# A change to a kernel

A Trainium2 kernel in raw Bass. Each change is traced through the code before it is run; then its result is given, and at the end why.

## The inputs

From the reference program:

~~~python
D_MODEL = 2048
BATCH = 1
SEQ = 256
DEPTH = 2
F32 = jnp.float32
ALPHA = (2.0 * DEPTH) ** 0.25
BETA = (8.0 * DEPTH) ** -0.25
RWKV_HEAD_DIM = 64
RWKV_DIM = D_MODEL // 2
RWKV_HEADS = RWKV_DIM // RWKV_HEAD_DIM
DECAY_LORA = 96
ICL_LORA = 96
GATE_LORA = 256
W_DECAY_SCALE = 0.606531
RWKV_GN_EPS = 64e-5
RWKV_SHIFT_COLS = 3 * RWKV_DIM + DECAY_LORA + ICL_LORA + GATE_LORA
GLA_HEADS = 4
GLA_VDIM = D_MODEL // 2
GLA_KDIM = GLA_VDIM // 2
GLA_DK = GLA_KDIM // GLA_HEADS
GLA_DV = GLA_VDIM // GLA_HEADS
GLA_GATE_LORA = 16
GLA_GATE_NORMALIZER = 16.0
GLA_CHUNK = 64
AB_IN = RWKV_SHIFT_COLS + 2 * GLA_KDIM + GLA_VDIM + GLA_GATE_LORA + GLA_VDIM
AB_OUT = RWKV_DIM + GLA_VDIM
DIFF_HEAD_DIM = 64
DIFF_V_DIM = 2 * DIFF_HEAD_DIM
DIFF_HEADS = D_MODEL // DIFF_V_DIM
DIFF_Q_DIM = DIFF_HEADS * 2 * DIFF_HEAD_DIM
DIFF_VDIM_TOT = DIFF_HEADS * DIFF_V_DIM
Q_BLOCK = 128
ROPE_THETA = 10000.0
D_FF = -(-(8 * D_MODEL) // (3 * 256)) * 256
N_EVEN = (DEPTH + 1) // 2
~~~

The reference program's inputs, by name, type and shape:

~~~text
x: float32 [1, 256, 2048]
c: float32 [1, 2048]
ada_w: float32 [2, 2, 2048, 6144]
ada_b: float32 [2, 2, 6144]
ln_g: float32 [2, 2, 2048]
ln_b: float32 [2, 2, 2048]
ffn_w_in: float32 [2, 2048, 11264]
ffn_w_out: float32 [2, 5632, 2048]
ab_w_in: float32 [1, 2048, 6608]
ab_w_out: float32 [1, 2048, 2048]
rwkv_mu: float32 [1, 3520]
rwkv_w0: float32 [1, 2, 1024]
rwkv_w_up: float32 [1, 2, 96, 1024]
rwkv_a0: float32 [1, 1024]
rwkv_a_up: float32 [1, 96, 1024]
rwkv_g_up: float32 [1, 256, 1024]
rwkv_k_k: float32 [1, 1024]
rwkv_k_a: float32 [1, 1024]
rwkv_r_k: float32 [1, 16, 64]
rwkv_gn_g: float32 [1, 1024]
rwkv_gn_b: float32 [1, 1024]
gla_gate_up: float32 [1, 2, 16, 512]
gla_gate_b: float32 [1, 2, 512]
gla_norm_g: float32 [1, 256]
diff_w_in: float32 [1, 2048, 6144]
diff_w_out: float32 [1, 2048, 2048]
diff_lambda: float32 [1, 4, 64]
diff_subln_g: float32 [1, 128]
~~~

## The kernel

This version passes the check below. Parts that the changes do not touch are left out, as marked.

~~~python
from contextlib import ExitStack
import numpy as np
import concourse.bass as bass
from concourse import mybir
ALU = mybir.AluOpType
ACT = mybir.ActivationFunctionType
F32 = mybir.dt.float32
F32R = mybir.dt.float32r
AX_X = mybir.AxisListType.X
P = 128
D = 2048
SEQ = 256
NT = SEQ // P
KT = D // P
W = 512
UK = 4
# ... lines 17 to 20 left out
PAIRS = RW // P
# ... lines 22 to 27 left out
GH = 4
# ... lines 29 to 35 left out
Z = Z_OG + GH * DV
ABC = -(-Z // W)
# ... lines 38 to 50 left out
T_ADA = 247
T_N = T_ADA + 192
TABS = (0, 128, 247, 343, 439)
C_ID, C_ONES, C_HEADS, C_SCORE, C_GLA, C_LEVEL, C_RESET, C_COS, C_SIN = (
# ... lines 55 to 58 left out
def constants():
# ... lines 60 to 70 left out
    for d in range(2):
        for lv in range(LEVELS):
            b = 1 << lv
            row, col = (p % CH)[:, None], np.arange(CH)[None, :]
            if d != (lv > 0):
                row, col = CH - 1 - row, CH - 1 - col
# ... lines 77 to 88 left out
def build_trunk(nc, x_in, c_in, ada_w, ada_b, ln_g, ln_b, ffn_w_in, ffn_w_out, ab_w_in, ab_w_out,
# ... lines 90 to 92 left out
    with ExitStack() as ctx:
        def sb(name, shape, dt=F32, stack=ctx):
            return stack.enter_context(nc.sbuf_tensor("s_" + name, shape, dt))
        def sem(name):
            return ctx.enter_context(nc.semaphore(name))
        cst = sb("cst", [P, C_N])
        tab = sb("tab", [P, T_N])
        ada = sb("ada", [P, 4, 48])
        silu_c = sb("silu_c", [P, KT])
# ... lines 102 to 107 left out
        adaw = sb("adaw", [P, 2, D])
        wide = sb("wide", [P, D])
# ... lines 110 to 155 left out
        R_GB = sb("R_GB", [P, 2, NU, P], stack=r2)
# ... lines 157 to 203 left out
        R_GA = rawf[:, 3 * NU * P:6 * NU * P].rearrange("p (b u n) -> p b u n", b=3, n=P)
# ... lines 205 to 210 left out
            "p d (c j) -> p d c j", j=CH + 2)[:, :, :, 0:CH]
        pa = ctx.enter_context(nc.psum_tensor("pa", [P, 2, W], F32))
# ... lines 213 to 219 stand in the diff
        G_att, G_kdt, G_out, G_turn = py[:, 0], pa[:, 0], (py[:, 1], pb[:, 0]), pb[:, 1]
        G_kv = {(0, 0): pt[:, 0, 0:DV], (0, 2): pt[:, 0, DV:2 * DV], (0, 1): pt[:, 1, 0:DV], (1, 3): pt[:, 1, DV:2 * DV],
                (1, 2): pa[:, 0, 0:DV], (1, 1): pa[:, 1, 0:DV]}
        ident = cst[:, C_ID:C_ID + P]
        ones = cst[:, C_ONES:C_ONES + P]
# ... lines 225 to 235 left out
        ada_flat = ada[:].rearrange("p a b -> p (a b)")
# ... lines 237 to 246 left out
        OUT_UNITS = ((0, 0), (0, 1), (0, 2), (1, 0), (1, 1), (1, 2), (0, 3), (1, 3),
                     (2, 0), (2, 1), (2, 2), (2, 3), (3, 0), (3, 1), (3, 2), (3, 3))
        OUT_GATE, OUT_LOAD = 53, 53
        def head_cols(j, h):
            at = BLOCKS.index((j, h // 4)) * W + h % 4 * P
            return slice(at, at + P)
        def pair_cols(j, m):
# ... lines 254 to 276 stand in the diff
        x_in_sem = sem("x_in_sem")
        tab_turned = sem("tab_turned")
# ... lines 279 to 284 left out
        wide_in = [sem(f"wide_in{s}") for s in range(2)]
        ada_step = sem("ada_step")
        fold_ready = sem("fold_ready")
        ada_cols = sem("ada_cols")
        ada_out = sem("ada_out")
# ... lines 290 to 294 left out
        in_done = sem("in_done")
        z0_out = sem("z0_out")
# ... lines 297 to 304 stand in the diff
        lora_mixed = sem("lora_mixed")
        lora_ready = sem("lora_ready")
# ... lines 307 to 348 left out
        head_done = sem("head_done")
# ... lines 350 to 420 left out
        block = ctx.enter_context(nc.Block())
        cond = ada_w.rearrange("a b (s i p) (j w) -> (a b) j s p i w", p=P, i=UK, w=W)
        quarters = ada_w.rearrange("a b (k p) (c n) -> (a b) p k c n", p=P, c=3)
        parts = ada_w.rearrange("a b (k p) (c n) -> (a b) c k p n", p=P, c=3)
        def load_unit(sp, c, s, src, width=W, first=False):
            if not first:
                sp.wait_ge(lo_done, c * 4 + s + 1)
            sp.dma_start(raw[:, s, :, 0:width], src).then_inc(raw_in[s], 16)
# ... lines 429 to 463 stand in the diff
            act.activation(wh[:, s % 2, :, 0:width], raw[:, s, :, 0:width], ACT.Copy).then_inc(hi_done, 1)
        def low(dve, c, s, width=W):
# ... lines 466 to 468 left out
        def low_first(dve, c, half):
            k = slice(2 * half, 2 * half + 2)
            dve.wait_ge(hi_done, c * 4 + 1)
            dve.tensor_tensor(wl[:, 0, k], raw[:, 0, k], wh[:, 0, k].bitcast(F32),
                              ALU.subtract).then_inc(lo_done if half else lo_first, 1)
        def load_first(sp, j, s, src):
            if not (isinstance(j, int) and j == 0):
                sp.wait_ge(ada_step, j * 17 + (4 * s - 12))
            sp.dma_start(raw[:, s], src).then_inc(raw_in[s], 16)
        def cond_unit(dve, j, s):
            for k in range(UK * s, UK * s + UK):
# ... lines 480 to 482 left out
                if k < 2:
                    dve.wait_ge(ada_step, j * 17 + 1)
                    dve.tensor_scalar(acc[:, k % 2], raw[:, s, i], silu_c[:, k:k + 1], None,
                                      ALU.mult).then_inc(ada_step, 1)
                else:
                    dve.wait_ge(ada_step, j * 17 + k)
                    dve.scalar_tensor_tensor(acc[:, k % 2], raw[:, s, i], silu_c[:, k:k + 1],
                                             acc[:, k % 2], ALU.mult, ALU.add).then_inc(ada_step, 1)
        def cond_sum(dve, j, first=False):
            dve.wait_ge(ada_step, j * 17 + 17)
            if not first:
                dve.wait_ge(ada_cols, j)
# ... lines 495 to 501 stand in the diff
                dve.tensor_scalar(wide[:], frm, silu_c[:, 0:1], None, ALU.mult).then_inc(ada_step, 1)
            else:
# ... lines 504 to 528 stand in the diff
            def quarter(tile):
                return tile.rearrange("p (a t) -> p a t", a=2)[:, :, QK * s:QK * s + QK]
# ... lines 531 to 556 stand in the diff
            dve.wait_ge(ada_step, g * 16 + (PART_STEPS + 16))
            dve.transpose(gate_bc[:], wide[:])
# ... lines 559 to 561 left out
        def diff_fold_turn(dve, g, half):
            dve.wait_ge(ada_step, g * 16 + (PART_STEPS + 16))
            dve.transpose(qkv[:, half, 5 * D // 2:3 * D], wide[:, half * D // 2:(half + 1) * D // 2])
# ... lines 565 to 570 left out
        def fold_cols(pe, g, n, bank=None):
            bank = pt[:, 1] if bank is None else bank
            pe.wait_ge(fold_ready, n)
            pe.wait_ge(ada_out, g + FIRST_JOBS)
            pe.matmul(bank[:, 0:64], cst[:, C_FOLD:C_FOLD + P], folded[:], start=True, stop=True).then_inc(ada_cols, 1)
        def fold_store(dve, g, bank=None):
            bank = pt[:, 1] if bank is None else bank
            dve.wait_ge(ada_cols, g + (FIRST_JOBS + 1))
# ... lines 579 to 582 left out
            ins.then_inc(ada_out, 1)
        def cond_cols(pe, j, first=False, bank=None):
            pe.wait_ge(ada_step, j * 17 + 18)
            if not first:
                pe.wait_ge(ada_out, j)
# ... lines 588 to 591 left out
            mm.then_inc(ada_cols, 1)
        def cond_store(dve, j, bank=None):
            bank = pt[:, 1] if bank is None else bank
            at = JOBS[j] * 4
            dve.wait_ge(ada_cols, j + 1)
            dve.tensor_tensor(ada_flat[:, at:at + 4], bank[:, 0:4], tab[:, T_ADA + at:T_ADA + at + 4],
                              ALU.add).then_inc(ada_out, 1)
        def multiply(pe, c, s, lhs, bank, width=W, start=True, stop=True, tile0=None, k0=None,
# ... lines 600 to 603 left out
            for i in range(NT):
                if free is not None:
                    pe.wait_ge(free[0], free[1] * 2 + 1 + i)
                for k in range(UK):
# ... lines 608 to 613 left out
                    kk = (k0 if k0 is not None else UK * s) + k
# ... lines 615 to 654 left out
        def turn_act(act, call, c, groups=range(0, 8)):
            shift = small[:, 16:32] if call else ada[:, 0, 0:16]
            for g in groups:
# ... lines 658 to 664 left out
                src = turn_bank(call, g)[:, 1, 0:SEQ]
# ... lines 666 to 687 left out
        def turn_dve(dve, call, c, part=None):
            shift = small[:, 16:32] if call else ada[:, 0, 0:16]
            def normal(q):
                if q == 0:
                    dve.wait_ge(end_rstd, call)
                cols = slice(q * W, (q + 1) * W)
# ... lines 694 to 736 left out
        def split_act(act, call):
            for g in range(KT // 2):
                act.activation(hth[:, 2 * g:2 * g + 2], xf[:, 2 * g:2 * g + 2], ACT.Copy).then_inc(split_hi, 1)
        def split_dve(dve, call):
            for g in range(KT // 2):
                dve.wait_ge(split_hi, call * 8 + g + 1)
                dve.tensor_tensor(htl[:, 2 * g:2 * g + 2], xf[:, 2 * g:2 * g + 2],
# ... lines 744 to 751 stand in the diff
                pe.wait_ge(gate_out, n * 4)
            elif n * 4 + g >= 2:
                pe.wait_ge(gate_out, n * 4 + g - 1)
            for m in range(4):
                k = 32 + 4 * g + m
                mm = pe.matmul(bank[:, m * P:(m + 1) * P], ada[:, n, k:k + 1].to_broadcast((P, P)), ident,
                               start=True, stop=True)
            mm.then_inc(gate_mm, 1)
        def gate_act(act, n, g, bank):
            act.wait_ge(gate_mm, n * 4 + g + 1)
            act.activation(gate_bc[:, g * W:(g + 1) * W], bank, ACT.Copy, bias=1.0).then_inc(gate_out, 1)
# ... lines 763 to 769 left out
        def end_block(dve, n, q):
            cols = slice(q * W, (q + 1) * W)
# ... lines 772 to 784 left out
        def end_last(dve, i, bank, free, scale):
            cols = slice(3 * W, 4 * W)
            dve.tensor_tensor(ysum[:, i, cols], bank, gate_bc[:, cols], ALU.mult).then_inc(free, 1)
            dve.drain()
            dve.scalar_tensor_tensor(xt[:, i, cols], xt[:, i, cols], scale, ysum[:, i, cols], ALU.mult, ALU.add)
            dve.drain()
            dve.bn_stats(stats[:, i, 3], xt[:, i, cols])
        def end_dve(dve, n):
            dve.drain()
            for i in range(NT):
                dve.bn_aggr(small[:, 88 + 2 * i:90 + 2 * i], stats[:, i].rearrange("p c s -> p (c s)"))
            dve.drain()
# ... lines 797 to 805 stand in the diff
            pool.wait_ge(end_var, n + 1)
            pool.tensor_tensor(small[:, 38:40], small[:, 34:36], small[:, 95:96].to_broadcast((P, NT)),
                               ALU.pow).then_inc(end_rstd, 1)
        def end_pool(pool, n, between=None):
            pool.wait_ge(ln_in, n * 32 + 32)
            quarters = [(i, slice(q * W, (q + 1) * W)) for q in range(4) for i in range(NT)]
            for m, (i, cols) in enumerate(quarters):
# ... lines 813 to 820 left out
            if between is not None:
                for i, cols in quarters[4:8]:
                    pool.tensor_tensor(xt[:, i, cols], xt[:, i, cols], lnb[:, cols], ALU.add)
                pool.drain().then_inc(x_partly, 1)
                between()
                quarters = quarters[0:4]
            for i, cols in quarters:
                pool.tensor_tensor(xt[:, i, cols], xt[:, i, cols], lnb[:, cols], ALU.add)
            pool.drain().then_inc(x_scaled, 1)
        def out_sp(sp, c0, wv, first=0):
# ... lines 831 to 841 stand in the diff
                for s in range(4):
                    if q or s >= ahead:
                        high(act, c0 + q, s)
                    if q and s == 0:
                        act.wait_ge(pa_done, n0 + q)
                        act.activation(ysum[:, 0, (q - 1) * W:q * W], pa[:, 0], ACT.Copy).then_inc(pa_free, 1)
                        act.wait_ge(unit_done, (c0 + q) * 4 + 2)
                        act.activation(ysum[:, 1, (q - 1) * W:q * W], pa[:, 1], ACT.Copy).then_inc(pa_free, 1)
# ... lines 850 to 852 left out
        def out_dve(dve, c0, n0, n, ahead=0):
            for q in range(4):
                for s in range(4):
                    if q or s >= ahead:
                        low(dve, c0 + q, s)
                    if q and s == 2:
                        if n == 0:
# ... lines 860 to 867 stand in the diff
            end_last(dve, 1, pa[:, 1], pa_free, ALPHA)
        def out_pe(pe, c0, n0, n, ready=None, last=None):
            def between(q, s):
                if last is not None and q == 0 and s == 0:
                    last()
                if last is not None and q == 0 and s == 2:
                    pe.wait_ge(head_done, GH)
# ... lines 875 to 918 left out
        def ffn_act(act, c0, f, n_pa, n):
            def gate_up(c, g, first=False):
# ... lines 921 to 926 left out
                act.activation(gu[:, 0], pa[:, 0], ACT.Silu).then_inc(pa_free, 1)
                high(act, c + 1, 1)
                act.wait_ge(unit_done, c * 4 + 6)
                act.activation(gu[:, 1], pa[:, 1], ACT.Silu).then_inc(pa_free, 1)
                high(act, c + 1, 2)
                high(act, c + 1, 3)
            def turned(g, to=guh):
                act.wait_ge(gu_turned, g + 1)
                act.activation(to[:, 0:2].rearrange("p k t -> p (k t)"), pt[:, 0], ACT.Copy)
                act.activation(to[:, 2:4].rearrange("p k t -> p (k t)"), pb[:, 0], ACT.Copy).then_inc(guh_ready, 1)
# ... lines 937 to 957 left out
        def ffn_dve(dve, c0, f, u0, n_end, p0):
# ... lines 959 to 1033 left out
            cols = slice(3 * W, 4 * W)
# ... lines 1035 to 1044 left out
        def ffn_pe(pe, c0, f, u0, n, p0):
# ... lines 1046 to 1070 left out
            def last(q):
                if q == 0:
                    turn(f + FG - 1)
                if q == 2:
                    pe.wait_ge(ada_out, FIRST_JOBS + (10 if f else 7))
# ... lines 1076 to 1120 left out
        def _(sp):
            sp.dma_start(cst[:], consts).then_inc(const_in, 16)
            sp.wait_ge(rows_zero, 1)
            for col, src in vectors():
                tile = max(i for i in range(4) if TABS[i] <= col)
                r = col - TABS[tile]
                sp.dma_start(rows[r:r + src.shape[0], tile, 0:src.shape[1]], src).then_inc(rows_in, 16)
            for j, job in enumerate(JOBS):
# ... lines 1129 to 1131 left out
                    sp.dma_start(xt[:], x_in[0].rearrange("(i p) d -> p i d", p=P)).then_inc(x_in_sem, 16)
            for q in range(FIRST_UNITS):
                c, s = block_of(q)
# ... lines 1135 to 1148 stand in the diff
                load_unit(sp, 13, s, ab_wo[s, :, :, 0:W])
            out_sp(sp, 13, ab_wo, first=1)
            ffn_sp(sp, C_FFN0, 0, 48, 5)
            dw = diff_w_in[0].rearrange("(s i p) n -> s p i n", p=P, i=UK)
            for u in range(48):
                j, g = BLOCKS[u // 4]
                load_unit(sp, u // 4 + C_DIFF, u % 4, dw[u % 4, :, :, j * D + g * W:j * D + (g + 1) * W])
                if u - 3 in PART_AT:
# ... lines 1157 to 1161 left out
                    sp.wait_ge(ada_step, 128 + k + (PART_STEPS - 1))
                    sp.dma_start(A_part[k % 2], parts[3, 1, k]).then_inc(wide_in[k % 2], 16)
# ... lines 1164 to 1168 left out
            for half in range(2):
                for i in range(NT):
                    sp.wait_ge(out_ready, 2 * half + i + 1)
                    cols = slice(half * D // 2, (half + 1) * D // 2)
                    sp.dma_start(out_v[:, i, cols], xt[:, i, cols]).then_inc(out_sem, 16)
            sp.wait_ge(out_sem, 64)
        @block.gpsimd
        def _(pool):
            pool.memset(rows[:], 0.0).then_inc(rows_zero, 1)
            pool.wait_ge(unit_done, 2 + 4 * ABC)
# ... lines 1179 to 1190 left out
            def gla_norm(h):
# ... lines 1192 to 1196 left out
                pool.tensor_tensor(small[:, 32:34], small[:, 28:30], half_neg.to_broadcast((P, NT)), ALU.pow).then_inc(g_rstd, 1)
# ... lines 1198 to 1234 left out
        def _(act):
# ... lines 1236 to 1288 left out
            def z_own(m):
                for j in range(3):
                    src = P1[:, j * SEQ:(j + 1) * SEQ] if j < 2 else P2[:, 0:SEQ]
# ... lines 1292 to 1346 left out
            def last_w(t):
                act.wait_ge(w_done, t + 1)
                act.activation(flat(R_WF), L2, ACT.Copy).then_inc(wf_ready, 1)
            def chain_x(c, i):
                act.wait_ge(x_done, 4 * c + i + 1)
                act.activation(flat(R_X), C1[:, 0:2 * CH], ACT.Copy).then_inc(xs_ready, 1)
            def chain_u(c, i):
                act.wait_ge(u_done, 4 * c + i + 1)
                act.activation(R_U[:, i:NU - i:NU - 1 - 2 * i], C1[:, 2 * CH:4 * CH].rearrange("p (d n) -> p d n", n=CH),
                               ACT.Copy, scale=-1.0).then_inc(u_ready, 1)
            def output(c):
# ... lines 1358 to 1360 left out
                act.activation(flat(R_y), C1[:, SEQ:W], ACT.Copy).then_inc(y_ready, 1)
            def gla_gate_act():
                act.wait_ge(gg_turned, 1)
                act.activation(L_gg[0:GLORA], P1[0:GLORA, 0:SEQ], ACT.Copy).then_inc(gg_ready, 1)
# ... lines 1365 to 1371 left out
            def gla_qk(h):
# ... lines 1373 to 1375 left out
                act.activation(L_qk[:, h].rearrange("p j t -> p (j t)"), G_qk[h], ACT.Copy).then_inc(g_qk, 1)
            def gla_exps(h):
                act.wait_ge(g_logs, h // 2 + 1)
                act.wait_ge(g_logit, GH)
# ... lines 1380 to 1387 left out
            def gla_kdt(h):
                act.wait_ge(g_kdt_done, h + 1)
                act.activation(L_kdt[:, h % 2].rearrange("p d i n -> p (d i n)"), G_kdt, ACT.Copy).then_inc(g_kdt, 1)
# ... lines 1391 to 1398 left out
            def gla_head(h):
# ... lines 1400 to 1403 left out
                ins.then_inc(head_done, 1)
            def split_high(g):
                if g >= 4:
                    act.wait_ge(head_done, g - 3)
                elif g == 0:
                    act.wait_ge(tail_done, PAIRS)
                act.activation(hth[:, 2 * g:2 * g + 2], xf[:, 2 * g:2 * g + 2], ACT.Copy).then_inc(split_hi, 1)
# ... lines 1411 to 1413 left out
            for t in range(-2, PAIRS + 1):
                c, n, m = t - 1, t + 1, t + 2
                lev, chain, front = 0 <= t < PAIRS, 0 <= c < PAIRS, 0 <= n < PAIRS
                if chain:
# ... lines 1418 to 1423 stand in the diff
                    gla_qk(2)
                if chain:
# ... lines 1426 to 1544 left out
            def out_evicted(q, i):
                last = max(o for o in range(16) if OUT_UNITS[o][0] == q)
# ... lines 1547 to 1581 left out
            def high_group(g):
                act.wait_ge(at_scaled, 2 * g + 2)
                b = BLOCKS.index((1, g))
                src = qkv[:, :, b * W:(b + 1) * W].rearrange("p i (j t) -> p j i t", t=P)
# ... lines 1586 to 1627 left out
        def _(dve):
            dve.sem_inc(lo_done, 4)
            dve.sem_inc(ada_step, 1)
# ... lines 1631 to 1647 left out
            def summed(q):
                c = block_of(q)[0]
                cols = slice(c * W, c * W + width_of(c))
                dve.wait_ge(unit_done, q + 3)
                dve.wait_ge(z1_out, min(q - ABC + 1, ABC))
                dve.tensor_tensor(z[:, 1, cols], z[:, 1, cols], (pa, pb)[q % 2][:, 1, 0:width_of(c)],
                                  ALU.add).then_inc(z1_summed, 1)
            for q in range(FIRST_UNITS):
                s, m = divmod(q, ABC)
                low(dve, q // 4, q % 4, width_of(block_of(q)[0]))
                if q - 2 >= ABC:
                    summed(q - 2)
                if s < 3 and m == ABC - 3:
                    quarter_store(dve, s + 1)
# ... lines 1662 to 1672 stand in the diff
                dve.tensor_tensor(R_lora[0:n, lo:hi], pad4[0:n, lo:hi, 0:SEQ], pad4[0:n, lo:hi, 2:2 + SEQ], ALU.add)
            dve.drain()
# ... lines 1675 to 1736 left out
            def masked(p, part):
# ... lines 1738 to 1740 left out
                to = R_GA[:, p % 3] if part < 2 else R_GB[:, p % 2]
# ... lines 1742 to 1865 left out
            for t in range(-2, PAIRS + 2):
                c, n, p = t - 1, t + 1, t - 2
                lev, chain, front, tail = 0 <= t < PAIRS, 0 <= c < PAIRS, 0 <= n < PAIRS, 0 <= p < PAIRS
                gla = t == PAIRS - 1
                if t > PAIRS:
# ... lines 1871 to 1878 stand in the diff
                if front:
                    shifts(n)
# ... lines 1881 to 1885 left out
                if lev:
# ... lines 1887 to 1898 left out
                if lev and not gla:
# ... lines 1900 to 1902 left out
                if chain and not gla:
                    state(c, 1)
# ... lines 1905 to 1910 stand in the diff
                    masked(t, 3)
                if front:
# ... lines 1913 to 1915 left out
                if lev:
# ... lines 1917 to 2013 left out
            def scaled(m):
                dve.wait_ge(at_oT, m + 1)
                to = qkv[:, :, pair_cols(1, m)].rearrange("p i (j t) -> p j i t", t=P)
                dve.tensor_scalar(to, at_pair_bank(m).rearrange("p (j i t) -> p j i t", j=2, t=P), small[:, 75:76], None,
                                  ALU.mult).then_inc(at_scaled, 1)
            def low_group(g):
                dve.wait_ge(at_hi, g + 1)
                b = BLOCKS.index((1, g))
                src = qkv[:, :, b * W:(b + 1) * W].rearrange("p i (j t) -> p j i t", t=P)
# ... lines 2023 to 2081 left out
            def centred(i, half):
                x, cols = xt[:, i, half * D // 2:(half + 1) * D // 2], slice(half * D // 2, (half + 1) * D // 2)
                dve.scalar_tensor_tensor(x, x, small[:, 88 + 2 * i:89 + 2 * i], lng[:, cols], ALU.subtract, ALU.mult)
            def finished(i, half):
                x, cols = xt[:, i, half * D // 2:(half + 1) * D // 2], slice(half * D // 2, (half + 1) * D // 2)
                dve.scalar_tensor_tensor(x, x, small[:, 38 + i:39 + i], lnb[:, cols], ALU.mult, ALU.add).then_inc(out_ready, 1)
# ... lines 2088 to 2099 left out
        def _(pe):
# ... lines 2101 to 2112 left out
            def first_unit(q):
# ... lines 2114 to 2118 left out
                for i in range(NT):
                    if i == 0 and s:
                        pe.wait_ge(z0_seeded, q - ABC + 1)
                    elif i == 0 and q >= 2:
                        pe.wait_ge(z0_out, q - 1)
                    elif i == 1 and q >= 2:
                        pe.wait_ge(*((z1_out, q - 1) if q - 2 < ABC else (z1_summed, q - 1 - ABC)))
                    for k in range(UK):
# ... lines 2127 to 2129 left out
                        pe.matmul(o, a_hi, w_hi, start=k == 0 and not seeded, stop=False, skip_group_check=seeded)
                        pe.matmul(o, a_hi, w_lo, start=False, stop=False, skip_group_check=seeded)
                        mm = pe.matmul(o, a_lo, w_hi, start=False, stop=k == UK - 1, skip_group_check=seeded)
                    mm.then_inc(unit_done if i else in_done, 1)
            for q in range(FIRST_UNITS):
# ... lines 2135 to 2146 stand in the diff
            pe.sem_inc(pa_free, 2 * ABC)
            for j, (a, b) in enumerate(((Z_WD, Z_AD), (Z_AD, Z_GD), (Z_GD, Z_GD + P), (Z_GD + P, Z_Q))):
                for i in range(NT):
                    at = (j % 2) * SEQ + i * P
                    mm = pe.transpose(py[0:b - a, j // 2, at:at + P], z[:, i, a:b], ident)
# ... lines 2152 to 2346 left out
            def gla_scores(h):
# ... lines 2348 to 2352 left out
                for d in range(2):
                    for i in range(NT):
                        ts_ = slice(i * P, (i + 1) * P)
                        mm = pe.matmul(G_att[:, (d * NT + i) * P:(d * NT + i + 1) * P], L_kb[:, h % 2, d, ts_],
                                       L_qb[:, h % 2, d, ts_], start=True, stop=True)
                mm.then_inc(g_att, 1)
            def gla_turn_k(h):
# ... lines 2360 to 2366 stand in the diff
                                          L_kd[:, h % 2, d, i * P:(i + 1) * P], ident)
                mm.then_inc(g_kdt_done, 1)
            def gla_kv(h):
                if h == 0:
                    pe.wait_ge(g_qk, GH)
# ... lines 2372 to 2391 left out
            def gla_cross(h):
                pe.wait_ge(g_states, h + 1)
                for d in range(2):
                    for i in range(1, NCH):
                        c = i if d == 0 else NCH - 1 - i
                        mm = pe.matmul(G_out[h % 2][c % 2 * CH:c % 2 * CH + CH, c // 2 * DV:c // 2 * DV + DV],
                                       L_qb[:, h % 2, d, c * CH:(c + 1) * CH], L_S[:, d, i - 1], start=False, stop=True,
                                       skip_group_check=True)
                mm.then_inc(g_o, 1)
            def gla_turn_out(h):
# ... lines 2402 to 2404 left out
                else:
                    pe.wait_ge(head_done, h)
                for j in range(2):
                    for i in range(NT):
# ... lines 2409 to 2425 stand in the diff
                lev, chain, front = 0 <= t < PAIRS, 0 <= c < PAIRS, 0 <= n < PAIRS
                if lev:
# ... lines 2428 to 2446 left out
                if chain:
                    chain_s(c, 0)
# ... lines 2449 to 2460 stand in the diff
                    level_v(t, 2)
                if chain:
# ... lines 2463 to 2467 left out
                if chain:
                    chain_s(c, 1)
# ... lines 2470 to 2481 stand in the diff
                if lev and not gla:
                    turn_ab(t, 0)
                if lev:
# ... lines 2485 to 2487 left out
                if gla:
                    pe.wait_ge(g_logit, GH)
                    scores(t, 2)
                    scores(t, 3)
                if chain:
                    chain_s(c, 2)
# ... lines 2494 to 2505 stand in the diff
                    level_v(t, 4)
                if t == PAIRS:
# ... lines 2508 to 2529 left out
                    bonus(n)
                if m < PAIRS:
# ... lines 2532 to 2538 stand in the diff
                if h:
                    gla_inner(h)
                if h + 1 < GH:
                    gla_scores(h + 1)
                gla_cross(h)
                if h + 1 < GH:
# ... lines 2545 to 2547 left out
                if h + 1 < GH:
                    gla_kv(h + 1)
                if h == 0:
# ... lines 2551 to 2557 stand in the diff
            turn_project(pe, 2, C_DIFF, 17 + FG)
            def turn_qk(h):
# ... lines 2560 to 2562 left out
                for j in range(2):
                    for i in range(NT):
                        mm = pe.transpose(pt[:, 0, j * SEQ + i * P:j * SEQ + (i + 1) * P], qkv[:, i, head_cols(j, h)], ident)
# ... lines 2566 to 2576 left out
            def turn_p(m):
# ... lines 2578 to 2582 left out
                if m == 5:
                    pe.wait_ge(ada_out, FIRST_JOBS + 9)
# ... lines 2585 to 2608 left out
            def slot(u):
# ... lines 2610 to 2621 left out
                if u == 7:
                    pe.wait_ge(lam_prod, 2)
                    pe.matmul(pb[:, 1, 0:1], ones[0:1, :], A_lam[0:1, 261:262], start=True, stop=True).then_inc(lam_mm, 1)
# ... lines 2625 to 2662 left out
~~~

## The check

Each version is built for the chip and then run in the instruction-level simulator with its race detector on. The run must end, and the outputs must be finite and agree with the reference within bounds. A version can fail by a data race, a semaphore race, a deadlock, NaN or inf, wrong values, a read of memory that it has not written, or a refusal by the build. The simulator fills memory that was never written with NaN and refuses most reads of bytes that still belong to an earlier tile.

## Change 1, to the kernel above

~~~diff
--- before.py
+++ after.py
@@ -213,7 +213,7 @@
         pb = ctx.enter_context(nc.psum_tensor("pb", [P, 2, W], F32))
         py = ctx.enter_context(nc.psum_tensor("py", [P, 2, W], F32))
         pt = ctx.enter_context(nc.psum_tensor("pt", [P, 2, W], F32))
-        L1, L2, BURST = py[:, 0], pt[:, 0], pa[:, 0]
+        L1, L2, ROWS = py[:, 0], pt[:, 0], pa[:, 0]
         C1, C2 = pb[:, 0], pb[:, 1]
         P1, P2, P3 = py[:, 1], pt[:, 1], pa[:, 1]
         G_gate, G_qk = (P2, P1, P3, P2), (L1, L2, L1, P2)
@@ -254,23 +254,20 @@
             at = BLOCKS.index((j, m // 2)) * W + m % 2 * 2 * P
             return slice(at, at + 2 * P)
         JOBS = (0, 4)
-        OUT_STEPS = ((1, 0), (1, 1), (1, 3), (2, 0), (2, 1), (2, 3), (3, 0), (3, 1))
         BLOCK_ORDER = (ABC - 1, *range(ABC - 1))
         FIRST_UNITS = 4 * ABC
         QK = KT // 4
         JOB_STEPS = 1 + len(JOBS) * 17
-        PAIR_LOADS = 8
-        LATE_LOADS = 3 * PAIR_LOADS
-        BURST_LOADS = LATE_LOADS + PAIR_LOADS
-        BURSTS = 32
-        TAIL_LOADS = BURST_LOADS + BURSTS
-        TAIL_STEPS = JOB_STEPS + 2 * BURST_LOADS
-        PART_STEPS = TAIL_STEPS + 2 * PAIR_LOADS - 48
-        PART_LOADS = TAIL_LOADS + PAIR_LOADS - 48
-        FIRST_JOBS = len(JOBS) + 3 + 2 - 3
-        LOAD_AT = [ABC * s + 2 + i for s in range(3) for i in range(PAIR_LOADS)] + [3 * ABC + 1 + i for i in range(PAIR_LOADS)]
-        BURSTS_IN = {-2: 1, -1: 3, 0: 4, 1: 4, 2: 4, 3: 4, 4: 3, 5: 3, 6: 3, 7: 3}
-        BURST_AT = 40
+        EARLY = sorted([(ABC * s + 2 + i, s + 1, i) for s in range(3) for i in range(8)]
+                       + [(q, 4, i) for i, q in enumerate((13, 14, 24, 26, 27, 37, 39, 40))]
+                       + [(q, 5, i) for i, q in enumerate(range(43, 51))])
+        EARLY_AT = [q for q, g, i in EARLY]
+        EARLY_IN = [sum(32 if g < 4 else 16 for q, g, i in EARLY[slot::2]) for slot in range(2)]
+        ROW_LOADS = 32
+        ROWS_IN = {-2: 2, -1: 6, 0: 4, 1: 4, 2: 2, 3: 4, 4: 4, 5: 4, 6: 2}
+        PART_STEPS = JOB_STEPS + 2 * len(EARLY) - 48
+        PART_IN = [n + 16 * (ROW_LOADS // 2) - 16 * 24 for n in EARLY_IN]
+        FIRST_JOBS = len(JOBS) + 5 - 3
         const_in = sem("const_in")
         rows_zero = sem("rows_zero")
         rows_in = sem("rows_in")
@@ -297,8 +294,10 @@
         z0_seeded = sem("z0_seeded")
         z1_out = sem("z1_out")
         z1_summed = sem("z1_summed")
-        burst_done = sem("burst_done")
-        burst_out = sem("burst_out")
+        rows_done = sem("rows_done")
+        rows_copied = sem("rows_copied")
+        rows_turned = sem("rows_turned")
+        rows_out = sem("rows_out")
         pa_free = sem("pa_free")
         lora_turned = sem("lora_turned")
         lora_padded = sem("lora_padded")
@@ -429,35 +428,26 @@
         def load_part(sp, u, slot, src):
             sp.wait_ge(ada_step, u + (PART_STEPS - 1))
             sp.dma_start(adaw[:, slot], src).then_inc(wide_in[slot], 16)
-        def pair_load(sp, n):
-            if n < BURST_LOADS:
-                if n >= 2:
-                    sp.wait_ge(ada_step, JOB_STEPS + 2 * (n - 1))
-            elif n >= TAIL_LOADS + 2:
-                sp.wait_ge(ada_step, TAIL_STEPS + 2 * (n - TAIL_LOADS - 1))
-            i = n % PAIR_LOADS
+        def early_load(sp, n):
+            q, g, i = EARLY[n]
+            if n >= 2:
+                sp.wait_ge(ada_step, JOB_STEPS + 2 * (n - 1))
             k = slice(2 * i, 2 * i + 2)
-            if n < LATE_LOADS:
-                s = 1 + n // PAIR_LOADS
+            if g < 4:
                 to = adaw[:, n % 2].rearrange("p (k c n) -> p k c n", k=2, c=2)
-                src = quarters[0, :, k, 0:2, s * W:(s + 1) * W]
+                src = quarters[0, :, k, 0:2, g * W:(g + 1) * W]
                 for kk in range(2):
                     sp.dma_start(to[:, kk], src[:, kk]).then_inc(wide_in[n % 2], 16)
-                return
-            to = adaw[:, n % 2].rearrange("p (k n) -> p k n", k=2)
-            c, half = (2, 0) if n < BURST_LOADS else (1, 1)
-            sp.dma_start(to, quarters[1 if half else 0, :, k, c, half * D // 2:(half + 1) * D // 2]).then_inc(wide_in[n % 2], 16)
-        def burst_load(sp, b):
-            n = BURST_LOADS + b
+            else:
+                to = adaw[:, n % 2].rearrange("p (k n) -> p k n", k=2)
+                cols = slice((g - 4) * D // 2, (g - 3) * D // 2)
+                sp.dma_start(to, quarters[0, :, k, 2, cols]).then_inc(wide_in[n % 2], 16)
+        def row_load(sp, b):
             if b < 2:
-                sp.wait_ge(ada_step, JOB_STEPS + 2 * (n - 1))
+                sp.wait_ge(ada_step, JOB_STEPS + 2 * (len(EARLY) + b - 1))
             else:
-                sp.wait_ge(burst_done, 2 * (b - 1))
-            col = (BURST_AT + b) * P
-            m, at = divmod(col, 3 * D)
-            to = adaw[:, n % 2].rearrange("p (k n) -> p k n", k=KT)
-            src = ada_w.rearrange("a b (k p) n -> (a b) p k n", p=P)[m, :, :, at:at + P]
-            sp.dma_start(to, src).then_inc(wide_in[n % 2], 16)
+                sp.wait_ge(rows_done, b - 1)
+            sp.dma_start(adaw[:, b % 2], parts[1, b // KT, b % KT]).then_inc(wide_in[b % 2], 16)
         def high(act, c, s, width=W):
             act.wait_ge(raw_in[s], c * 16 + (16 * len(JOBS) + 16))
             act.wait_ge(unit_done, c * 4 + s + 1)
@@ -495,7 +485,7 @@
             dve.tensor_tensor(asum[:], acc[:, 0], acc[:, 1], ALU.add).then_inc(ada_step, 1)
         def part_step(dve, u, half, slot, k, taken=None, frm=None):
             frm = adaw[:, slot] if frm is None else frm
-            dve.wait_ge(wide_in[slot], half * 16 + (8 * PART_LOADS + 16 + 8 * LATE_LOADS))
+            dve.wait_ge(wide_in[slot], half * 16 + (PART_IN[slot] + 16))
             if isinstance(k, int) and k == 0:
                 if taken is not None:
                     dve.wait_ge(ada_cols, FIRST_JOBS + taken)
@@ -504,25 +494,25 @@
                 dve.wait_ge(ada_step, u + PART_STEPS)
                 dve.scalar_tensor_tensor(wide[:], frm, silu_c[:, bass.ds(k, 1)], wide[:], ALU.mult,
                                          ALU.add).then_inc(ada_step, 1)
-        def loaded(n):
-            return wide_in[n % 2], 16 * (n // 2 + 1 + min(n // 2 + 1, LATE_LOADS // 2))
-        def pair_step(dve, n):
-            i = n % PAIR_LOADS
-            dve.wait_ge(*loaded(n))
-            at = JOB_STEPS + 2 * n if n < BURST_LOADS else TAIL_STEPS + 2 * (n - TAIL_LOADS)
+        def early_step(dve, n):
+            q, g, i = EARLY[n]
+            dve.wait_ge(wide_in[n % 2], sum(32 if EARLY[m][1] < 4 else 16 for m in range(n % 2, n + 1, 2)))
             for kk in range(2):
-                frm, to, k = adaw[:, n % 2, kk * D // 2:(kk + 1) * D // 2], wide[:, 0:D // 2], 2 * i + kk
+                frm, k = adaw[:, n % 2, kk * D // 2:(kk + 1) * D // 2], 2 * i + kk
+                to = wide[:, 0:D // 2] if g < 4 else wide[:, D // 2:D]
                 if k == 0:
-                    dve.wait_ge(ada_cols, len(JOBS) + (n // PAIR_LOADS if n < BURST_LOADS else 4))
+                    dve.wait_ge(ada_cols, len(JOBS) + {1: 0, 2: 1, 3: 2, 4: 0, 5: 4}[g])
                     dve.tensor_scalar(to, frm, silu_c[:, 0:1], None, ALU.mult).then_inc(ada_step, 1)
                 else:
-                    dve.wait_ge(ada_step, at + kk)
+                    dve.wait_ge(ada_step, JOB_STEPS + 2 * n + kk)
                     dve.scalar_tensor_tensor(to, frm, silu_c[:, k:k + 1], to, ALU.mult, ALU.add).then_inc(ada_step, 1)
-        def half_cols(pe, m, steps):
-            pe.wait_ge(ada_step, steps)
-            pe.wait_ge(ada_out, len(JOBS) + m)
-            for j in range(PAIR_LOADS):
-                mm = pe.matmul(pt[:, 1, j:j + 1], wide[:, j * P:(j + 1) * P], ones[:, 0:1], start=(j == 0), stop=True,
+        def early_cols(pe, g):
+            last = max(n for n in range(len(EARLY)) if EARLY[n][1] == g)
+            pe.wait_ge(ada_step, JOB_STEPS + 2 * last + 2)
+            pe.wait_ge(ada_out, len(JOBS) + g - 1)
+            at = 0 if g < 4 else D // 2
+            for j in range(8):
+                mm = pe.matmul(pt[:, 1, j:j + 1], wide[:, at + j * P:at + (j + 1) * P], ones[:, 0:1], start=(j == 0), stop=True,
                                skip_group_check=True)
             mm.then_inc(ada_cols, 1)
         def quarter_store(dve, s):
@@ -531,26 +521,34 @@
             dve.wait_ge(ada_cols, len(JOBS) + s)
             dve.tensor_tensor(quarter(ada_flat[:, 0:2 * KT]), pt[:, 1, 0:8].rearrange("p (a t) -> p a t", a=2),
                               quarter(tab[:, T_ADA:T_ADA + 2 * KT]), ALU.add).then_inc(ada_out, 1)
-        def half_store(dve, m, at):
-            dve.wait_ge(ada_cols, len(JOBS) + m + 1)
+        def half_store(dve, g):
+            at = 32 + (g - 4) * 8
+            dve.wait_ge(ada_cols, len(JOBS) + g)
             dve.tensor_tensor(ada_flat[:, at:at + 8], pt[:, 1, 0:8], tab[:, T_ADA + at:T_ADA + at + 8],
                               ALU.add).then_inc(ada_out, 1)
-        def burst(pe, b, half):
-            n = BURST_LOADS + b
-            if half == 0:
-                pe.wait_ge(*loaded(n))
-            col = BURST[:, half * BURSTS + b:half * BURSTS + b + 1]
-            block = adaw[:, n % 2].rearrange("p (k n) -> p k n", k=KT)
-            for k in range(half * KT // 2, (half + 1) * KT // 2):
-                mm = pe.matmul(col, block[:, k], silu_c[:, k:k + 1], start=(k == half * KT // 2),
-                               stop=(k == (half + 1) * KT // 2 - 1), skip_group_check=True)
-            mm.then_inc(burst_done, 1)
-        def burst_store(dve):
-            to = ada_flat[:, BURST_AT:BURST_AT + BURSTS]
-            dve.wait_ge(burst_done, 2 * BURSTS)
-            dve.tensor_tensor(to, BURST[:, 0:BURSTS], tab[:, T_ADA + BURST_AT:T_ADA + BURST_AT + BURSTS], ALU.add)
-            dve.drain()
-            dve.tensor_tensor(to, to, BURST[:, BURSTS:2 * BURSTS], ALU.add).then_inc(burst_out, 1)
+        def row_products(pe, b):
+            k = b % KT
+            pe.wait_ge(wide_in[b % 2], EARLY_IN[b % 2] + 16 * (b // 2) + 16)
+            if b == KT:
+                pe.wait_ge(rows_out, 1)
+            for j in range(4):
+                mm = pe.matmul(ROWS[32 * j:32 * j + 32], silu_c[:, k:k + 1].to_broadcast((P, 32)), adaw[:, b % 2, j * W:(j + 1) * W],
+                               start=(k == 0), stop=(k == KT - 1), skip_group_check=True)
+            mm.then_inc(rows_done, 1)
+        def rows_copy(act, m):
+            act.wait_ge(rows_done, KT * m + KT)
+            act.activation(wide[:, 0:W], ROWS, ACT.Copy).then_inc(rows_copied, 1)
+        def rows_turn(pe, m):
+            pe.wait_ge(rows_copied, m + 1)
+            for j in range(4):
+                mm = pe.transpose(ROWS[:, j * P:(j + 1) * P], wide[:, j * P:(j + 1) * P], ident)
+            mm.then_inc(rows_turned, 1)
+        def rows_store(dve, m):
+            dve.wait_ge(rows_turned, m + 1)
+            at = 48 + KT * m
+            dve.tensor_tensor(ada_flat[:, at:at + KT].rearrange("p (j b) -> p j b", j=4),
+                              ROWS.rearrange("p (b j r) -> p j b r", j=4, r=32)[:, :, :, 0],
+                              tab[:, T_ADA + at:T_ADA + at + KT].rearrange("p (j b) -> p j b", j=4), ALU.add).then_inc(rows_out, 1)
         def diff_part(dve, k):
             part_step(dve, 128 + k, 64 + k // 2, k % 2, k, 8, frm=A_part[k % 2])
         def fold_turn(dve, g):
@@ -744,8 +742,7 @@
                                   hth[:, 2 * g:2 * g + 2].bitcast(F32), ALU.subtract).then_inc(split_lo, 1)
         def gate_pe(pe, n, g, bank, late=False):
             if g == 0 and n == 0:
-                pe.wait_ge(ada_out, len(JOBS) + 4)
-                pe.wait_ge(burst_out, 1)
+                pe.wait_ge(ada_out, len(JOBS) + 5)
             elif g == 0:
                 pe.wait_ge(ada_out, FIRST_JOBS + 3 * n + 1)
             if late:
@@ -797,9 +794,6 @@
             for i in range(NT):
                 ins = dve.tensor_scalar(small[:, 34 + i:35 + i], small[:, 89 + 2 * i:90 + 2 * i], EPS, None, ALU.add)
             ins.then_inc(end_var, 1)
-            if n == 0:
-                half_store(dve, 4, 72)
-                dve.drain()
             if n < 3:
                 factors_dve(dve, n + 1)
         def end_norm(pool, n):
@@ -831,11 +825,6 @@
             for q in range(first, 4):
                 for s in range(4):
                     load_unit(sp, c0 + q, s, wv[s, :, :, q * W:(q + 1) * W])
-                    if (q, s) in OUT_STEPS:
-                        n = TAIL_LOADS + OUT_STEPS.index((q, s))
-                        if n == TAIL_LOADS:
-                            sp.wait_ge(head_done, GH)
-                        pair_load(sp, n)
         def out_act(act, c0, n0, n, ahead=0):
             end_load(act, n)
             for q in range(4):
@@ -860,8 +849,6 @@
                             dve.wait_ge(x_in_sem, 32)
                         dve.wait_ge(pa_free, 2 + 2 * (n0 + q))
                         end_block(dve, n, q - 1)
-                    if (q, s) in OUT_STEPS:
-                        pair_step(dve, TAIL_LOADS + OUT_STEPS.index((q, s)))
             dve.wait_ge(pa_done, n0 + 4)
             end_last(dve, 0, pa[:, 0], pa_free, ALPHA)
             dve.wait_ge(unit_done, (c0 + 4) * 4 + 2)
@@ -1135,14 +1122,14 @@
                 if q < 4:
                     sp.wait_ge(ada_step, len(JOBS) * 17 + (4 * q - 12))
                 load_unit(sp, q // 4, q % 4, ab_w[s, :, :, c * W:c * W + width_of(c)], width_of(c), first=q < 4)
-                for n, at in enumerate(LOAD_AT):
-                    if q == (LOAD_AT[n - 2] + 3 if n >= 2 else n + 1):
-                        pair_load(sp, n)
-            for b in range(BURSTS):
-                if b == BURSTS - 3:
+                for n in range(len(EARLY)):
+                    if q == (EARLY_AT[n - 2] + 3 if n >= 2 else n + 1):
+                        early_load(sp, n)
+            for b in range(ROW_LOADS):
+                if b == ROW_LOADS - 1:
                     sp.wait_ge(rk_turned, PAIRS)
                     sp.dma_start(L_up[0:GLORA], gla_gate_up[0].rearrange("a r n -> r a n")).then_inc(gla_in, 16)
-                burst_load(sp, b)
+                row_load(sp, b)
             ab_wo = ab_w_out[0].rearrange("(s i p) n -> s p i n", p=P, i=UK)
             sp.wait_ge(tail_done, PAIRS)
             for s in range(4):
@@ -1418,6 +1405,8 @@
                     chain_x(c, 0)
                 if t == PAIRS - 1:
                     gla_gate_act()
+                if t in (2, PAIRS - 1):
+                    rows_copy(act, 0 if t == 2 else 1)
                 if lev:
                     level_v(t, 1)
                 if t == PAIRS:
@@ -1662,11 +1651,13 @@
                     first_factors(dve, s + 1)
                 if s < 3 and m == ABC - 1:
                     turn_dve(dve, 0, 0, part=s + 1)
-                if q in LOAD_AT:
-                    pair_step(dve, LOAD_AT.index(q))
+                if q == 43:
+                    half_store(dve, 4)
+                if q in EARLY_AT:
+                    early_step(dve, EARLY_AT.index(q))
             summed(FIRST_UNITS - 2)
             summed(FIRST_UNITS - 1)
-            half_store(dve, 3, 32)
+            half_store(dve, 5)
             dve.wait_ge(lora_padded, 1)
             pad4 = R_pad
             for lo, hi, n in ((0, 2, LORA), (2, 4, P)):
@@ -1871,8 +1862,6 @@
                     break
                 if lev:
                     level_q(t, 1)
-                if t == PAIRS:
-                    burst_store(dve)
                 if gla:
                     normed(p)
                     logits(0)
@@ -1905,6 +1894,8 @@
                 if lev:
                     level_t(t, 2)
                     level_q(t, 3)
+                if t in (2, PAIRS - 1):
+                    rows_store(dve, 0 if t == 2 else 1)
                 if gla:
                     masked(t, 2)
                 if lev:
@@ -2135,12 +2126,12 @@
                 s, m = divmod(q, ABC)
                 first_unit(q)
                 if s < 3 and m == ABC - 4:
-                    half_cols(pe, s, JOB_STEPS + 2 * PAIR_LOADS * (s + 1))
+                    early_cols(pe, s + 1)
                 if s < 3 and m == ABC - 3:
                     pe.wait_ge(ada_out, len(JOBS) + s + 1)
                     turn_pe(pe, 0, range(2 * s + 2, 2 * s + 4))
-                if q == FIRST_UNITS - 3:
-                    half_cols(pe, 3, TAIL_STEPS)
+                if q in (41, FIRST_UNITS - 1):
+                    early_cols(pe, 4 if q == 41 else 5)
             pe.wait_ge(z0_out, FIRST_UNITS)
             pe.wait_ge(z1_summed, FIRST_UNITS - ABC)
             pe.sem_inc(pa_done, ABC)
@@ -2360,7 +2351,7 @@
                 if h:
                     pe.wait_ge(g_states, h)
                 else:
-                    pe.wait_ge(burst_out, 1)
+                    pe.wait_ge(rows_out, 2)
                 for d in range(2):
                     for i in range(NT):
                         mm = pe.transpose(G_kdt[:, (d * NT + i) * P:(d * NT + i + 1) * P],
@@ -2409,17 +2400,22 @@
                         mm = pe.transpose(G_turn[:, j * SEQ + i * P:j * SEQ + (i + 1) * P],
                                           L_o[:, h % 2, i, j * P:(j + 1) * P], ident)
                 mm.then_inc(g_oT, 1)
-            halves = [(b, half) for b in range(BURSTS) for half in range(2)]
-            def bursts(t, at):
-                first_half = 2 * sum(BURSTS_IN[i] for i in range(-2, t))
-                if lev and at < 6:
-                    mine = (at,)
-                elif lev:
-                    mine = range(6, 2 * BURSTS_IN[t])
+            def rows_at(t, at):
+                if t not in ROWS_IN:
+                    if t == PAIRS - 1 and at == 1:
+                        rows_turn(pe, 1)
+                    return
+                b = sum(ROWS_IN[i] for i in range(-2, t))
+                if t < 0:
+                    mine = range(ROWS_IN[t]) if at == 3 else ()
+                elif t == 2:
+                    if at == 0:
+                        rows_turn(pe, 0)
+                    mine = (at - 2,) if at >= 2 else ()
                 else:
-                    mine = range(2 * BURSTS_IN[t]) if at == 6 else ()
+                    mine = (at,) if at < ROWS_IN[t] else ()
                 for i in mine:
-                    burst(pe, *halves[first_half + i])
+                    row_products(pe, b + i)
             for t in range(-2, PAIRS + 1):
                 gla = t == PAIRS - 1
                 c, n, m = t - 1, t + 1, t + 2
@@ -2449,12 +2445,10 @@
                 if lev and not gla:
                     scores(t, 2)
                 if lev:
-                    bursts(t, 0)
+                    rows_at(t, 0)
                     level_q(t, 2)
                 if chain:
                     chain_x(c, 1)
-                if lev:
-                    bursts(t, 1)
                 if n >= 0 and not gla:
                     head_sums(n, t - 2)
                 if lev:
@@ -2470,12 +2464,10 @@
                 if lev and not gla:
                     scores(t, 3)
                 if lev:
-                    bursts(t, 2)
+                    rows_at(t, 1)
                     level_q(t, 3)
                 if chain:
                     chain_x(c, 2)
-                if lev:
-                    bursts(t, 3)
                 if t == PAIRS:
                     gla_scores(0)
                     gla_turn_k(0)
@@ -2494,12 +2486,10 @@
                 if lev and not gla:
                     turn_ab(t, 1)
                 if lev:
-                    bursts(t, 4)
+                    rows_at(t, 2)
                     level_q(t, 4)
                 if chain:
                     chain_x(c, 3)
-                if lev:
-                    bursts(t, 5)
                 if lev and not gla:
                     turn_v(t)
                 if lev:
@@ -2532,7 +2522,7 @@
                     z_turn(m)
                     up_decays(m)
                 if t < PAIRS:
-                    bursts(t, 6)
+                    rows_at(t, 3)
                 if front:
                     first(n)
             for h in range(GH):
@@ -2551,7 +2541,6 @@
                     head_sums(PAIRS + 2, PAIRS - 1)
             pe.wait_ge(tail_done, PAIRS)
             out_pe(pe, 13, 13, 0, ready=split_lo, last=lambda: gla_turn_out(GH - 1))
-            half_cols(pe, 4, TAIL_STEPS + 2 * PAIR_LOADS)
             pe.sem_inc(pb_free, 2)
             pe.sem_inc(py_free, 2)
             ffn_pe(pe, C_FFN0, 0, 0, 1, 48)
~~~

### Trace

1. Hunks in order.
- `BURST` becomes `ROWS`, still `pa[:, 0]`.
- The schedule constants become `EARLY`, `EARLY_IN`, `ROWS_IN`, `PART_IN`.
- Semaphores `burst_done`/`burst_out` become `rows_done`, `rows_copied`, `rows_turned`, `rows_out`.
- `pair_load`/`burst_load` become `early_load`/`row_load` into `adaw`, counted on `wide_in`.
- `part_step` gets a new threshold.
- `early_step` now also writes `wide[:, D//2:D]`; `early_cols` uses `pt[:, 1]`; `half_store` takes `g`.
- Four row helpers are new.
- `gate_pe` waits `ada_out` 7; the tail store in `end_dve` goes, and the out-phase loads and steps go.
- SP, ACT, DVE and PE call sites move; `gla_turn_k(0)` waits `rows_out` 2; the last `half_cols` goes.

2. Schedule numbers. AB_IN is 6608, so ABC is taken as 13 and FIRST_UNITS as 52 (the `Z_OG` lines are left out; `q == 43` and `range(43, 51)` agree). Sorted `EARLY`: n 0-7 is g1 (q 2-9), n 8,9 g4 (13,14), n 10-17 g2 (15-22), n 18-20 g4 (24,26,27), n 21-28 g3 (28-35), n 29-31 g4 (37,39,40), n 32-39 g5 (43-50). All q differ, so `EARLY_AT.index(q)` is unambiguous. Each slot has 12 double loads and 8 single ones: 384+128 = 512.

3. Do the later thresholds still fit? JOB_STEPS = 35. PART_STEPS = 35+80-48 = 67; before, 35+64+16-48 = 67. PART_IN = 512+256-384 = 384, so `part_step` waits `half*16+400`; before, 8·24+16+8·24 = 400. At half 24 that is 784, one load past 768 = 512+16·16. FIRST_JOBS is 4 either way. The counts agree.

4. Early loads and steps. Load n waits `JOB_STEPS + 2*(n-1)`, which is step n-2 complete, the last reader of its slot. `early_step(8)` waits 4·32+16 = 144 on slot 0. Load 10 is issued only after step 8, so no later increment can fill that wait. Could DVE wait on a load SP cannot reach? Load n is issued at q = EARLY_AT[n-2]+3. n=10 is issued at 16 and used at 15; SP at 16 needs `low(12)` and step 8. n=39 is issued at 51 and used at 50; SP at 51 needs `low(47)`. n=20 is issued and used at 27. There is no cycle.

5. `wide` halves. g1-g3 use the lower half and wait `ada_cols` 2, 3, 4, each the previous PE read. g4 uses the upper half from n=8, and g5 waits `ada_cols` 6, which is `early_cols(4)`. PE order is g1 (q9), g2 (22), g3 (35), g4 (41), g5 (51), which matches the count. Whether another name overlays the upper half of `wide` is in lines left out; `part_step` later writes all of it under the same name.

6. `pt[:, 1]`. `early_cols(4)` at q=41 waits `ada_out` 5, the third quarter store on DVE at q=36. Can turn groups 6,7, issued by PE at 36, still be in that bank? `first_unit(39)` is the first unit with s=3, and its inputs are K tiles 12-15, which those groups produce, so their evacuation precedes q=41; the exact wait lines are left out. `early_cols(4)` needs steps 35+64-2+2 = 99, reached at DVE q=40. `half_store(4)` at 43 gives `ada_out` 6, and `early_cols(5)` waits 6 and steps 115. `half_store(5)` stands where the old `half_store(3)` stood, so whatever kept later P2 writers behind that DVE read is kept.

7. Columns. g4 and g5 read chunk 2 of `quarters[0]`, cols 0:1024 and 1024:2048, and store at 32 and 40. Rows m=0,1 take `parts[1, m]` and store at 48 and 64. Together these cover 32..79, which formerly 32..39, 40..71 and 72..79 covered. `gate_pe(0)` reads 32..47 after `ada_out` 7, both half stores. `factors_dve(1)` reads columns DVE itself stored at t=2 and t=7; `end_dve` drains lie between.

8. Row loads. b=0 waits 35+2·39 = 113 (step 38, slot 0) and b=1 waits 115. b≥2 waits `rows_done` b-1, product b-2. PE waits 512+16·(b//2)+16: 528 for b=0, 768 for b=31. These match.

9. Row operands. The stationary operand is `[128,32]` broadcast, the moving one `[128,512]`, and the output is `ROWS[32j:32j+32]`, 512 fp32, exactly one bank. Starts 0/32/64/96 are the allowed column tiles, and the Trainium skill (PSUM — Partial Sum Buffer) puts a `first_mm` clear on one bank and the quadrants written, so four groups with `start=(k == 0)` do not clear each other.

10. Transpose mapping. After the copy, `wide[32q+r, n]` holds column 512q+n. Block j transposed gives ROWS[p, 128j+32q+r] = column 512q+128j+p, tile 4q+j. The store's view `(b j r) -> p j b r` names the block b and the quadrant j, and the destination index is j·4+b, i.e. 4q+block. The values are right. Only one tensor input is in PSUM.

11. Trips of `rows_at`. Sums: t=-2 gives b 0,1; -1 gives 2-7; 0 gives 8-11; 1 gives 12-15; 2 gives 16,17 (at 2,3); 3 gives 18-21; 4 gives 22-25; 5 gives 26-29; 6 gives 30,31. That is 32 in all. t=7 at 1 runs `rows_turn(1)`.

12. Cycle at t=2? ACT `rows_copy(0)` needs `rows_done` 16, finished at t=1. PE `rows_turn(0)` at place 0 needs that copy. DVE `rows_store(0)` follows `level_q(t, 3)`; PE issues its `level_q(t, 3)` before place 2, where b=16 waits `rows_out` 1. The level bodies are left out, but nothing printed makes DVE need later PE work. ROWS is overwritten only after `rows_copied`, and restarted only after `rows_out`.

13. Cycle at t=7? `rows_copy(1)` stands behind `gla_gate_act`, which waits `gg_turned`. ACT's `level_v(t, 1)` already stands behind that and feeds PE before place 1. `rows_done` 32 was reached at t=6. `rows_store(1)` follows, and `gla_turn_k(0)` at t=8 waits `rows_out` 2 before reusing `pa[:, 0]`.

14. SP waits `rk_turned` PAIRS before load 31, and product 31 is at t=6, place 1; formerly load 29 fed t=7. Could `rk_turned` 8 come later in t=6? Its increment is left out. `z_own` takes two of its three sources from P1, which suggests `z_turn(m)` turns r and k there; pair 7 is then t=5, before `rows_at(5, 3)` runs product 29, which releases load 31. That fits the placement, but stays the least certain point.

15. Removed waits. SP's `head_done` wait guarded `adaw` after the bursts. The first FFN `load_part` now finds `ada_step` 114 already met. It is issued behind loads whose `lo_done` waits need out-phase `low`/`high`, later than `rows_store(1)` on DVE and than PE's `head_done` wait, so PE's reads of slots 0 and 1 are over. `wide` is next written by DVE, which itself waited `rows_turned` 2. The dropped `half_cols(4)` wait before `sem_inc(pb_free, 2)` guarded only `pt` and `wide`; PE has waited `head_done` GH inside `out_pe`.

16. Weighing. No printed line shows a fault. The riskiest new access is 512-column row accumulation, copy and turn in `pa[:, 0]`, closed by `rows_copied`, `rows_turned`, and `pe.wait_ge(rows_out, 2)`. What remains is a possible deadlock through the unseen `rk_turned`, or an unseen overlay of `wide` or `pa[:, 0]`. The version is expected to pass.

Verdict before the run: it passes the check (chance of passing: 83 in 100).

### Result

The version passed the check. It also gave the right result on a Trainium2 chip.

## Why change 1 passed

A near version deadlocked:

~~~text
DeadlockException: Deadlock detected!
simulate(): machine quiescent with 48 timeline(s) still parked — deadlock:
  core 0 I-1294: parked on SemWait { wait: SyncWait { sync_type: semaphore, id: 173, ant_name: Some("ys_var"), wait_mode: sem_ge_imm, wait_value: Some(2), wait_reg: None }, receive_overhead_ns: 8 }
  core 0 I-2258: parked on SemWait { wait: SyncWait { sync_type: semaphore, id: 245, ant_name: Some("x_done"), wait_mode: sem_ge_imm, wait_value: Some(8), wait_reg: None }, receive_overhead_ns: 8 }
[cut]
~~~

From that version to this one:

~~~diff
--- before.py
+++ after.py
@@ -265,5 +265,5 @@
         EARLY_IN = [sum(32 if g < 4 else 16 for q, g, i in EARLY[slot::2]) for slot in range(2)]
         ROW_LOADS = 32
-        ROWS_IN = {-2: 2, -1: 4, 0: 4, 1: 4, 2: 4, 3: 2, 4: 4, 5: 4, 6: 4}
+        ROWS_IN = {-2: 2, -1: 6, 0: 4, 1: 4, 2: 2, 3: 4, 4: 4, 5: 4, 6: 2}
         PART_STEPS = JOB_STEPS + 2 * len(EARLY) - 48
         PART_IN = [n + 16 * (ROW_LOADS // 2) - 16 * 24 for n in EARLY_IN]
@@ -1406,6 +1406,6 @@
                 if t == PAIRS - 1:
                     gla_gate_act()
-                if t in (3, PAIRS - 1):
-                    rows_copy(act, 0 if t == 3 else 1)
+                if t in (2, PAIRS - 1):
+                    rows_copy(act, 0 if t == 2 else 1)
                 if lev:
                     level_v(t, 1)
@@ -1895,6 +1895,6 @@
                     level_t(t, 2)
                     level_q(t, 3)
-                if t in (3, PAIRS - 1):
-                    rows_store(dve, 0 if t == 3 else 1)
+                if t in (2, PAIRS - 1):
+                    rows_store(dve, 0 if t == 2 else 1)
                 if gla:
                     masked(t, 2)
@@ -2409,10 +2409,10 @@
                 if t < 0:
                     mine = range(ROWS_IN[t]) if at == 3 else ()
-                elif t == 3:
+                elif t == 2:
                     if at == 0:
                         rows_turn(pe, 0)
                     mine = (at - 2,) if at >= 2 else ()
                 else:
-                    mine = (at,)
+                    mine = (at,) if at < ROWS_IN[t] else ()
                 for i in mine:
                     row_products(pe, b + i)
~~~

The easiest place to break was the second use of `ROWS`. `row_products(pe, 16)` waits for `rows_out` 1, and that increment follows `rows_turn(0)`, which is on the same PE queue. The turn must therefore be issued before product 16. With `{-2: 2, -1: 6, 0: 4, 1: 4}`, exactly 2+6+4+4 = 16 products precede t=2. `elif t == 2:` then issues `rows_turn(pe, 0)` at place 0, and `mine = (at - 2,) if at >= 2` puts products 16 and 17 at places 2 and 3. ACT's copy and DVE's store also stand at t=2.

In the near version 2+4+4+4 = 14 products precede t=2, so `mine = (at,)` puts product 16 at place 2 of t=2. The turn is at t=3, later in the same program. PE waits for `rows_out` 1, which only its own later turn can bring about.

The message fits. `x_done` 8 is `4 * c + i + 1` with c=1, i=3, hence t=2, and PE issues `chain_x(c, 3)` just after `rows_at(t, 2)`. The PE wait itself is in the part cut, so the pair is likely, though the printed order alone makes the deadlock certain. The `ys_var` wait is likely downstream. The rule comes from the code: an in-order queue cannot wait for its own later instruction.

The trace in hindsight. Step 12 decided it: turn at place 0, product 16 at place 2, with `rows_done` 16 reached at t=1. Step 11 supplied the counts. Step 12 passed over the level bodies, step 14 guessed where `rk_turned` is incremented, steps 5 and 6 left the overlay of `wide` and the turn evacuation to unseen lines, and step 15 relied on the unprinted issue order of the FFN loads. The simulator pass settles these doubts for the checker: no deadlock through `rk_turned` and no reported overlay conflict. The chip run separately gave the right result.

To carry over. When products are redistributed over loop trips and one waits for a buffer to be drained, sum the products before each trip and check that the same queue issues the draining step before the first product that waits for it.
